# A change to a kernel

A Trainium2 kernel in Tile. Each change is traced through the code before it is run; then its result is given, and at the end why.

## The inputs

From the reference program:

~~~python
D_MODEL = 1024
BATCH = 1
SEQ = 2048
DEPTH = 1
GRID_W = 64
F32 = jnp.float32
EPS = 1e-6
HY_WIDTH = D_MODEL // 4
NA_HEAD_DIM = 64
NA_WIDTH = D_MODEL // 2
NA_HEADS = NA_WIDTH // NA_HEAD_DIM
POOL_WIDTH = D_MODEL // 4
POOL_WINDOWS = (2, 4, 8, 16)
POOL_GROUPS = len(POOL_WINDOWS)
POOL_GROUP_DIM = POOL_WIDTH // POOL_GROUPS
IN_WIDTH = 3 * HY_WIDTH + 3 * NA_WIDTH + POOL_WIDTH
SHORT_CONV = 3
FILTER_EMB = 33
FILTER_BANDS = (FILTER_EMB - 1) // 2
FILTER_HIDDEN = 64
DECAY_FAST = 0.3
DECAY_SLOW = 1.5
DECAY_TARGET = 1e-2
NA_KH_MAX = 8
NA_KW = 16
N_EXPERTS = 16
EC_CAPACITY = 2
EXPERT_FF = 2 * D_MODEL
kernel_name = 'hybrid_hyena_natten_pool_ecmoe_encoder'
_drawn_inputs = setup_inputs
def setup_inputs(seed: int = 0) -> dict:
    key = jax.random.key(seed)
    ks = jax.random.split(key, 24)
    n = lambda k, s, sc: jax.random.normal(k, s, F32) * sc
    gain = lambda k, s: 1.0 + 0.02 * jax.random.normal(k, s, F32)
    L_ = DEPTH
    return {
        'x': jax.random.normal(ks[0], (BATCH, SEQ, D_MODEL), F32),
        'norm1_g': gain(ks[1], (L_, D_MODEL)),
        'w_in': n(ks[2], (L_, D_MODEL, IN_WIDTH), D_MODEL ** -0.5),
        'hy_short_w': n(ks[3], (L_, SHORT_CONV, 3 * HY_WIDTH), SHORT_CONV ** -0.5),
        'hy_short_b': n(ks[4], (L_, 3 * HY_WIDTH), 0.02),
        'hy_f_w1': n(ks[5], (L_, FILTER_EMB, FILTER_HIDDEN), FILTER_EMB ** -0.5),
        'hy_f_b1': n(ks[6], (L_, FILTER_HIDDEN), 0.02),
        'hy_f_w2': n(ks[7], (L_, FILTER_HIDDEN, FILTER_HIDDEN), FILTER_HIDDEN ** -0.5),
        'hy_f_b2': n(ks[8], (L_, FILTER_HIDDEN), 0.02),
        'hy_f_wout': n(ks[9], (L_, FILTER_HIDDEN, 2 * HY_WIDTH), FILTER_HIDDEN ** -0.5),
        'hy_f_freq': gain(ks[10], (L_, FILTER_HIDDEN)),
        'hy_skip': n(ks[11], (L_, HY_WIDTH), 1.0),
        'na_rpb': n(ks[12], (L_, NA_HEADS, 2 * NA_KH_MAX - 1, 2 * NA_KW - 1), 0.02),
        'pool_w': n(ks[13], (L_, POOL_GROUPS, POOL_GROUP_DIM, POOL_GROUP_DIM), POOL_GROUP_DIM ** -0.5),
        'pool_scale': 1.0 + 0.1 * jax.random.normal(ks[14], (L_, POOL_WIDTH), F32),
        'mix_norm_g': gain(ks[15], (L_, D_MODEL)),
        'w_out': n(ks[16], (L_, D_MODEL, D_MODEL), D_MODEL ** -0.5),
        'norm2_g': gain(ks[17], (L_, D_MODEL)),
        'w_router': n(ks[18], (L_, D_MODEL, N_EXPERTS), D_MODEL ** -0.5),
        'w_gate': n(ks[19], (L_, N_EXPERTS, D_MODEL, EXPERT_FF), D_MODEL ** -0.5),
        'w_up': n(ks[20], (L_, N_EXPERTS, D_MODEL, EXPERT_FF), D_MODEL ** -0.5),
        'w_down': n(ks[21], (L_, N_EXPERTS, EXPERT_FF, D_MODEL), EXPERT_FF ** -0.5),
        'final_g': gain(ks[22], (D_MODEL,)),
    }
def setup_inputs(seed=0):
    import zlib
    import numpy as np
    out = dict(_drawn_inputs(seed))
    spreads = {}
    factors = {'hy_short_b': 3.504,
     'hy_f_b1': 3.81,
     'hy_f_b2': 3.735,
     'hy_f_freq': 4.953,
     'na_rpb': 4.748,
     'mix_norm_g': 3.292,
     'norm2_g': 4.972,
     'final_g': 2.827}
    for name, (base, spread) in spreads.items():
        noise = np.random.default_rng([zlib.crc32(name.encode()), seed]).standard_normal(out[name].shape)
        drawn = base * np.exp(spread * noise) if base else spread * noise
        out[name] = __import__('jax').numpy.asarray(drawn.astype(out[name].dtype))
    for name, factor in factors.items():
        out[name] = (out[name] * factor).astype(out[name].dtype)
    return out
~~~

## The kernel

This version passes the check below. Parts that the changes do not touch are left out, as marked.

~~~python
import contextlib
import itertools
import math
import numpy as np
import concourse.bass as bass
import concourse.tile as tile
from concourse import mybir
F = mybir.dt.float32
R = mybir.dt.float32r
BF = mybir.dt.bfloat16
I32 = mybir.dt.int32
U32 = mybir.dt.uint32
AF = mybir.ActivationFunctionType
OP = mybir.AluOpType
AX = mybir.AxisListType
PSUM = bass.MemoryType.PSUM
DRAM = bass.MemoryType.DRAM
L = 2048
D = 1024
EPS = 1e-6
NE = 16
CAP = 256
FF = 2048
BIG = 1.0e30
MAGIC = 12582912.0
TWO_PI_BELOW = 6.283185
def _consts():
# ... lines 28 to 42 left out
        inv[:, 1, :, a, :] = -np.sin(tt) * (2.0 / 4096.0)
    alt = 1.0 - 2.0 * (n1 % 2)
    fwd[:, :, 0, 0, 1] = alt[:, None]
    inv[0, 1, :, 0, :] = alt[None, :] * (2.0 / 4096.0)
    c["dft_f"] = np.ascontiguousarray(fwd.reshape(128, 16, 2, 128)).astype(np.float32)
    c["dft_i"] = np.ascontiguousarray(inv.reshape(128, 16, 2, 128)).astype(np.float32)
    k2 = np.arange(16)
    ph = 2.0 * np.pi * ((n2[:, None] * k2[None, :]) % 16) / 16.0
    cs, sn = np.cos(ph), np.sin(ph)
    ph32 = 2.0 * np.pi * ((n2[:, None] * (1 + 2 * k2[None, :])) % 32) / 32.0
    c32, s32 = np.cos(ph32), np.sin(ph32)
    z = np.zeros((4, 2, 16, 2, 4, 16))
    zw = np.zeros_like(z)
    iv = np.zeros((2, 4, 16, 4, 2, 16))
    for s in range(4):
        z[s, 0, :, 0, s, :] = cs
        z[s, 1, :, 0, s, :] = sn
        z[s, 0, :, 1, s, :] = -sn
        z[s, 1, :, 1, s, :] = cs
        zw[s, :, :, 0, s, :] = -z[s, :, :, 1, s, :]
        zw[s, :, :, 1, s, :] = z[s, :, :, 0, s, :]
        iv[0, s, :, s, 0, :] = cs.T
        iv[1, s, :, s, 0, :] = -sn.T
        iv[0, s, :, s, 1, :] = sn.T
        iv[1, s, :, s, 1, :] = cs.T
    z0, zw0, iv0 = z.copy(), zw.copy(), iv.copy()
    z0[0] = 0.0
    zw0[0] = 0.0
    iv0[:, 0] = 0.0
    alt2 = 1.0 - 2.0 * (n2 % 2)
    z0[0, 0, :, 0, 0, 0] = 1.0
    z0[0, 0, :, 1, 0, 0] = alt2
    iv0[0, 0, 0, 0, 0, :] = 0.5
    iv0[1, 0, 0, 0, 0, :] = 0.5 * alt2
    for q in range(1, 8):
        z0[0, 0, :, 0, 0, q] = cs[:, q]
        z0[0, 0, :, 1, 0, q] = -sn[:, q]
        zw0[0, 0, :, 0, 0, q] = sn[:, q]
        zw0[0, 0, :, 1, 0, q] = cs[:, q]
        iv0[0, 0, q, 0, 0, :] = cs[:, q]
        iv0[1, 0, q, 0, 0, :] = -sn[:, q]
    for q in range(8):
        z0[0, 1, :, 0, 0, 8 + q] = c32[:, q]
        z0[0, 1, :, 1, 0, 8 + q] = -s32[:, q]
        zw0[0, 1, :, 0, 0, 8 + q] = s32[:, q]
        zw0[0, 1, :, 1, 0, 8 + q] = c32[:, q]
        iv0[0, 0, 8 + q, 0, 1, :] = c32[:, q]
        iv0[1, 0, 8 + q, 0, 1, :] = -s32[:, q]
    mats = [m.reshape(128, 128) for m in (z, zw, iv, z0, zw0, iv0)]
    c["dft_2"] = np.ascontiguousarray(np.stack(mats, axis=1)).astype(np.float32)
    f32 = np.float32
    t = np.linspace(0.0, 1.0, L, dtype=f32)[:, None]
    ang = (f32(2.0 * math.pi) * np.arange(L, dtype=f32)[:, None] / f32(L)).astype(f32)
    fb = np.linspace(1e-4, 15, 16, dtype=f32)[None, :]
    arg = (fb * ang).astype(f32)
    z = np.concatenate([t, np.cos(arg), -np.sin(arg)], axis=-1).astype(f32)
    rev = np.zeros(L, dtype=np.int64)
    rev[1:] = L - np.arange(1, L)
    c["feat"] = np.ascontiguousarray(np.stack([z.T, z[rev].T], axis=1))
    deltas = np.abs(np.linspace(math.log(1e-2) / 0.3, math.log(1e-2) / 1.5, 256, dtype=f32))
    dec = np.exp((-t * deltas).astype(f32)).astype(f32)
    decr = dec[rev].copy()
    decr[0] = 0.0
    dd = np.stack([dec.reshape(128, 16, 256), decr.reshape(128, 16, 256)], axis=2)
    c["decay"] = np.ascontiguousarray(dd)
    wr = np.zeros((128, 2), f32)
    edge = np.zeros((128, 2, 16), f32)
    for g, w in enumerate((2, 4, 8, 16)):
        rows = slice((g % 2) * 64, (g % 2) * 64 + 64)
        wr[rows, g // 2] = 1.0 / w
        for q in range(16):
            tt = q if q < 8 else L - 16 + q
            cnt = min(L, tt + w // 2) - max(0, tt - w // 2)
            edge[rows, g // 2, q] = f32(1.0) / f32(cnt)
    c["pool_e"] = np.concatenate([wr, edge.reshape(128, 32)], axis=1)
    p = np.arange(128)
    c["same_e"] = (p[:, None] % 16 == p[None, :] % 16).astype(f32)
    c["prev_e"] = ((p[:, None] % 16 == p[None, :] % 16) & (p[:, None] // 16 < p[None, :] // 16)).astype(f32)
    c["iota"] = np.tile(np.arange(256, dtype=f32)[None], (128, 1))
# ... lines 122 to 126 left out
def _layouts(a):
    f = np.zeros((128, 451), np.float32)
    f[0:33, 0:64] = a["hy_f_w1"][0]
    for h in range(2):
        r = slice(h * 64, h * 64 + 64)
        f[r, 64 + h * 64:128 + h * 64] = a["hy_f_w2"][0]
        f[r, 192:448] = a["hy_f_wout"][0][:, h * 256:h * 256 + 256]
        for q, n in enumerate(("hy_f_b1", "hy_f_b2", "hy_f_freq")):
            f[r, 448 + q] = a[n][0]
    g = np.zeros((128, 258), np.float32)
    for k in range(4):
        r = (k % 2) * 64
        g[r:r + 64, (k // 2) * 128 + r:(k // 2) * 128 + r + 64] = a["pool_w"][0][k]
    g[:, 256:258] = a["pool_scale"][0].reshape(2, 128).T
    h = np.zeros((128, 26), np.float32)
    h[:, 0:18] = a["hy_short_w"][0].reshape(3, 6, 128).transpose(2, 1, 0).reshape(128, 18)
    h[:, 18:24] = a["hy_short_b"][0].reshape(6, 128).T
    h[:, 24:26] = a["hy_skip"][0].reshape(2, 128).T
    rpb = a["na_rpb"][0][:, ::-1, ::-1].reshape(2, 4, 15, 31).transpose(0, 2, 1, 3)
    return {"par_f": f, "par_p": g, "par_h": h, "rpb_r": np.ascontiguousarray(rpb).reshape(120, 31)}
def _bc(ap, n, rows=128):
    return bass.AP(tensor=ap.tensor, offset=ap.offset, ap=[[0, rows], [1, n]])
class Trunk:
    def __init__(self, tc, i, o, c):
        self.tc, self.nc, self.i, self.o, self.c = tc, tc.nc, i, o, c
        self.n = 0
    def name(self, s):
        self.n += 1
        return f"{s}_{self.n}"
    def sb(self, pool, shape, tag, dt=F, bufs=None):
        kw = {} if bufs is None else {"bufs": bufs}
        return pool.tile(list(shape), dt, tag=tag, name=self.name(tag), **kw)
    def bank(self, tag, shape=(128, 512)):
        pool, bufs = self.psb[tag]
        return pool.tile(list(shape), F, tag=tag, name=self.name(tag), bufs=bufs)
    def rms(self, pool, ss, n, w):
        a = self.sb(pool, [128, w], f"rms_a{w}", bufs=2)
        self.nc.gpsimd.tensor_scalar(a, ss, 1.0 / n, EPS, op0=OP.mult, op1=OP.add)
        r = self.sb(pool, [128, w], f"rms_r{w}", bufs=2)
        self.nc.gpsimd.tensor_tensor(r, a, self.mhalf[:, 0:w], op=OP.pow)
        self.mark = self.nc.cur_bb.bb.instructions[-1]
        return r
    def split(self, hi, lo, src):
        self.nc.scalar.activation(hi, src, AF.Copy)
        self.nc.vector.tensor_tensor(lo, src, hi.bitcast(F), op=OP.subtract)
    def mm3(self, out, lh, ll, rh, rl, start, stop):
        mm = self.nc.tensor.matmul
        mm(out, lhsT=lh, rhs=rh, start=start, stop=False)
        mm(out, lhsT=lh, rhs=rl, start=False, stop=False)
        mm(out, lhsT=ll, rhs=rh, start=False, stop=stop)
    def proj(self, pool, half):
        nc, i = self.nc, self.i
        x = i["x"].rearrange("b s d -> (b s) d")
        w_in = i["w_in"][0].rearrange("(c p) n -> p c n", p=128)
        if half == 0:
            self.g1 = self.sb(pool, [128, D], "g1", bufs=1)
        hh, hl = [], []
        for ch in range(2):
            chunk = half * 2 + ch
            th = self.sb(pool, [128, 8, 512], "hT_h", R, bufs=2)
            tl = self.sb(pool, [128, 8, 512], "hT_l", R, bufs=2)
            for t in range(4):
                xt = self.sb(pool, [128, D], "x1", bufs=3)
                nc.sync.dma_start(xt, x[(chunk * 4 + t) * 128:(chunk * 4 + t + 1) * 128])
                if chunk + t == 0:
                    nc.sync.dma_start(self.g1, _bc(i["norm1_g"], D))
                sq = self.sb(pool, [128, D], "sq1", BF, bufs=1)
                ss = self.sb(pool, [128, 1], "ss1", bufs=3)
                nc.scalar.activation(sq, xt, AF.Square, accum_out=ss)
                rs = self.rms(pool, ss, D, 1)
                nc.vector.scalar_tensor_tensor(xt, xt, rs, self.g1, op0=OP.mult, op1=OP.mult)
                for q in range(2):
                    pt = self.bank("tp")
                    for d in range(4):
                        dd = q * 4 + d
                        nc.tensor.transpose(pt[:, d * 128:(d + 1) * 128], xt[:, dd * 128:(dd + 1) * 128], self.ident)
                    pv = pt.rearrange("p (d t) -> p d t", d=4)
                    self.split(th[:, q * 4:q * 4 + 4, t * 128:(t + 1) * 128],
                               tl[:, q * 4:q * 4 + 4, t * 128:(t + 1) * 128], pv)
            hh.append(th)
            hl.append(tl)
        for s in (9, 0, 1, 2, 5, 6, 7, 8, 3, 4):
            if s == 3:
                rows = slice(half * 16, half * 16 + 16)
                for k, (c0, k0, nk) in enumerate(self.CB):
                    nc.gpsimd.dma_start(self.Vc[k][rows], self.Vd.rearrange("(r c) n -> r c n", c=64)[rows, k0:k0 + nk])
            wh, wl = [], []
            for q in range(2):
                raw = self.sb(pool, [128, 4, 256], "w1_r", bufs=2)
                nc.sync.dma_start(raw, w_in[:, q * 4:q * 4 + 4, s * 256:(s + 1) * 256])
                h = self.sb(pool, [128, 4, 256], "w1_h", R, bufs=4)
                l = self.sb(pool, [128, 4, 256], "w1_l", R, bufs=4)
                self.split(h, l, raw)
                wh += [h[:, d] for d in range(4)]
                wl += [l[:, d] for d in range(4)]
            for ch in range(2):
                chunk = half * 2 + ch
                for m in range(2):
                    pt = self.bank("mm")
                    if s in (7, 8):
                        for t2 in range(2):
                            sl = slice((m * 2 + t2) * 128, (m * 2 + t2 + 1) * 128)
                            for d in range(8):
                                self.mm3(pt[:, t2 * 256:(t2 + 1) * 256], hh[ch][:, d, sl], hl[ch][:, d, sl],
                                         wh[d], wl[d], d == 0, d == 7)
                        ev = self.sb(pool, [128, 2, 256], "e2", bufs=6)
                        nc.scalar.activation(ev, pt.rearrange("p (a b) -> p a b", a=2), AF.Copy)
                        t0 = (chunk * 4 + m * 2) * 128
                        dst = self.Vd[t0:t0 + 256, (s - 7) * 256:(s - 6) * 256]
                        nc.scalar.dma_start(dst.rearrange("(a p) n -> p a n", p=128), ev)
                        yield s
                        continue
                    for d in range(8):
                        self.mm3(pt, wh[d][:, m * 128:(m + 1) * 128], wl[d][:, m * 128:(m + 1) * 128],
                                 hh[ch][:, d, :], hl[ch][:, d, :], d == 0, d == 7)
                    tok = slice(chunk * 512, chunk * 512 + 512)
                    if s in (3, 4):
# ... lines 244 to 251 left out
                        for eng, dst, src in ((nc.scalar, self.QHd, qh), (nc.gpsimd, self.QLd, ql)):
                            eng.dma_start(dst[r0:r0 + 128, tok].bitcast(F), src.rearrange("p b r c -> p (b r c)").bitcast(F))
                    elif s in (5, 6):
                        kh = self.sb(pool, [128, 512], "e2", R, bufs=6)
                        kl = self.sb(pool, [128, 512], "e2", R, bufs=6)
                        self.split(kh, kl, pt)
                        r0 = (s - 5) * 256 + m * 128
                        nc.scalar.dma_start(self.KHd[r0:r0 + 128, tok].bitcast(F), kh.bitcast(F))
                        nc.gpsimd.dma_start(self.KLd[r0:r0 + 128, tok].bitcast(F), kl.bitcast(F))
                    else:
                        ev = self.sb(pool, [128, 512], "e2", bufs=6)
                        nc.scalar.activation(ev, pt, AF.Copy)
                        r0 = (s if s < 3 else 3) * 256 + m * 128
                        nc.scalar.dma_start(self.Ud[r0:r0 + 128, tok], ev)
                    yield s
    def filt(self, pool):
        nc, i, c = self.nc, self.i, self.c
        sb = lambda shape, tag, dt=F, bufs=1: self.sb(pool, shape, tag, dt, bufs)
        t2 = lambda shape=(128, 512): sb(shape, "t2", F, 8)
        t4 = lambda shape: sb(shape, "t4", F, 5)
        pf = sb([128, 451], "f_par")
        nc.gpsimd.dma_start(pf, c["par_f"])
        nc.gpsimd.dma_start(self.d2, c["dft_2"])
        w1, w2, wo = pf[0:33, 0:64], pf[:, 64:192], pf[:, 192:448]
        par = sb([128, 4], "fpar")
        nc.vector.tensor_copy(par[:, 0:3], pf[:, 448:451])
        nc.vector.tensor_scalar(par[:, 3:4], par[:, 2:3], 1.0 / (2.0 * math.pi), None, op0=OP.mult)
        def sine(out, src, b):
            u, k, r = t2(), t2(), t2()
            nc.vector.tensor_scalar(u, src, par[:, b:b + 1], par[:, 3:4], op0=OP.add, op1=OP.mult)
            nc.vector.tensor_scalar(k, u, MAGIC, None, op0=OP.add)
            nc.vector.scalar_tensor_tensor(r, k, MAGIC, u, op0=OP.subtract, op1=OP.subtract, reverse1=True)
            nc.scalar.activation(out, r, AF.Sin, scale=TWO_PI_BELOW)
# ... lines 285 to 321 left out
        for g4 in range(8):
# ... lines 323 to 334 left out
    def to_groups(self, ev, dst, a, n0, pa):
        self.nc.scalar.activation(ev, pa, AF.Copy)
        v = dst.rearrange("(a g) (r n) c -> a (g r) n c", a=2, n=16)
        self.nc.scalar.dma_start(v[a, :, n0:n0 + 2, :], ev)
    def hyena(self, pool):
        nc, i, c = self.nc, self.i, self.c
        sb = lambda shape, tag, dt=F, bufs=1: self.sb(pool, shape, tag, dt, bufs)
        t2 = lambda: sb([128, 2, 256], "t2", F, 4)
        t4 = lambda shape: sb(shape, "t4", F, 5)
        ph = sb([128, 26], "hy_par")
        nc.gpsimd.dma_start(ph, c["par_h"])
        sw = ph[:, 0:18].rearrange("p (t k) -> p t k", k=3)
        sbias, skip = ph[:, 18:24], ph[:, 24:26]
        N = 1024
        def conv(t, y, part):
            u = t4([128, N + 2])
            a = part * N
            lo, hi = max(a - 1, 0), min(a + N + 1, L)
            if part == 0:
                nc.gpsimd.memset(u[:, 0:1], 0.0)
            else:
                nc.gpsimd.memset(u[:, N + 1:N + 2], 0.0)
            nc.gpsimd.dma_start(u[:, lo - a + 1:hi - a + 1], self.Ud[t * 128:(t + 1) * 128, lo:hi])
            nc.scalar.activation(y, u[:, 1:N + 1], AF.Identity, scale=sw[:, t, 1:2], bias=sbias[:, t:t + 1])
            nc.vector.scalar_tensor_tensor(y, u[:, 0:N], sw[:, t, 0:1], y, op0=OP.mult, op1=OP.add)
            nc.vector.scalar_tensor_tensor(y, u[:, 2:N + 2], sw[:, t, 2:3], y, op0=OP.mult, op1=OP.add)
        zs = [sb([128, L], f"hy_z{h}") for h in range(2)]
        zt = [sb([128, 8, 256], "hy_zt", F, 2) for q in range(2)]
        for h in range(2):
            z = zs[h]
            for part in range(2):
                zp = z[:, part * N:part * N + N]
                x1 = t4([128, N])
                conv(2 + h, x1, part)
                conv(4 + h, zp, part)
# ... lines 370 to 372 left out
            for q in range(4):
                pt = self.bank("fl", (128, 4, 128))
                for e in range(4):
                    nc.tensor.transpose(pt[:, e, :], zv[:, q * 4 + e, :], self.ident)
                nc.scalar.activation(zt[q // 2][:, (q % 2) * 4:(q % 2) * 4 + 4, h * 128:h * 128 + 128], pt, AF.Copy)
            yield
        for q in range(8):
# ... lines 380 to 382 left out
            for a in range(2):
                pa = self.bank("fl", (128, 2, 256))
                for e in range(2):
                    nn = n0 + e
                    nc.tensor.matmul(pa[:, e, :], lhsT=fm[:, e, a, :], rhs=zt[nn // 8][:, nn % 8, :], start=True, stop=True)
                self.to_groups(t2(), self.Zd, a, n0, pa)
            yield
        for g4 in range(8):
            gr = slice(g4 * 4, g4 * 4 + 4)
            at = t4([128, 4, 256])
            nc.gpsimd.dma_start(at, self.Zd[gr].rearrange("g p n -> p g n"))
            h1 = t4([128, 4, 256])
            h2 = t4([128, 4, 256])
            src = self.Hd[gr].rearrange("g p n -> p g n")
            nc.gpsimd.dma_start(h1[0:64], src[0:64])
            if g4:
                nc.gpsimd.dma_start(h1[64:128], src[0:64])
            else:
                nc.gpsimd.dma_start(h1[64:128, 1:4], src[0:64, 1:4])
                nc.gpsimd.dma_start(h1[65:128, 0], src[1:64, 0])
                nc.gpsimd.dma_start(h1[64:65, 0], src[64:65, 0])
            for q in range(2):
                nc.gpsimd.dma_start(h2[q * 64:q * 64 + 64], src[64:128])
            for g2 in range(2):
                gs = slice(g2 * 2, g2 * 2 + 2)
                pz = self.bank("fl", (128, 2, 256))
                for e in range(2):
                    k = 3 if g4 * 4 + g2 * 2 + e == 0 else 0
                    nc.tensor.matmul(pz[:, e, :], lhsT=self.d2[:, k, :], rhs=at[:, g2 * 2 + e, :], start=True, stop=True)
                y1 = t2()
                nc.vector.tensor_tensor(y1, pz, h1[:, gs], op=OP.mult)
                pw = self.bank("fl", (128, 2, 256))
                for e in range(2):
                    k = 3 if g4 * 4 + g2 * 2 + e == 0 else 0
                    nc.tensor.matmul(pw[:, e, :], lhsT=self.d2[:, k + 1, :], rhs=at[:, g2 * 2 + e, :], start=True, stop=True)
                y2 = t2()
                nc.vector.tensor_tensor(y2, pw, h2[:, gs], op=OP.mult)
                nc.vector.tensor_tensor(y1, y1, y2, op=OP.add)
                pb = self.bank("fl", (128, 2, 256))
                for e in range(2):
                    k = 5 if g4 * 4 + g2 * 2 + e == 0 else 2
                    nc.tensor.matmul(pb[:, e, :], lhsT=self.d2[:, k, :], rhs=y1[:, e, :], start=True, stop=True)
                bt = t2()
                nc.scalar.activation(bt, pb, AF.Copy)
                g0 = g4 * 4 + g2 * 2
                nc.scalar.dma_start(self.Bd[g0:g0 + 2].rearrange("g p n -> p g n"), bt)
                yield
        x0 = []
        for h in range(2):
            x = sb([128, L], "hy_zt", F, 2)
            for part in range(2):
                conv(h, x[:, part * N:part * N + N], part)
            x0.append(x)
            yield
        bv = self.Bd.rearrange("(a g) (r n) c -> (g r) a n c", a=2, n=16)
        for q in range(8):
            gi = sb([128, 2, 2, 128], "f_dft", F, 2)
            nc.gpsimd.dma_start(gi, c["dft_i"][:, q * 2:q * 2 + 2])
            bt = t4([128, 2, 2, 256])
            nc.gpsimd.dma_start(bt, bv[:, :, q * 2:q * 2 + 2, :])
            py = self.bank("fl", (128, 2, 2, 128))
            for h in range(2):
                for e in range(2):
                    for a in range(2):
                        nc.tensor.matmul(py[:, h, e, :], lhsT=bt[:, a, e, h * 128:h * 128 + 128], rhs=gi[:, e, a, :],
                                         start=a == 0, stop=a == 1)
            for h in range(2):
                zv = zs[h].rearrange("p (a b) -> p b a", b=16)[:, q * 2:q * 2 + 2, :]
                nc.vector.scalar_tensor_tensor(zv, zv, skip[:, h:h + 1], py[:, h], op0=OP.mult, op1=OP.add)
            yield
        for h in range(2):
            nc.gpsimd.tensor_tensor(x0[h], x0[h], zs[h], op=OP.mult)
            nc.gpsimd.dma_start(self.Yhd[h * 128:(h + 1) * 128, :], x0[h])
            yield
    def pooling(self, pool):
        nc, i, c = self.nc, self.i, self.c
        sb = lambda shape, tag, dt=F, bufs=1: self.sb(pool, shape, tag, dt, bufs)
        pp_ = sb([128, 258], "po_par")
        nc.gpsimd.dma_start(pp_, c["par_p"])
        pw = pp_[:, 0:256].rearrange("p (h n) -> p h n", h=2)
        scale = pp_[:, 256:258]
        pe = sb([128, 34], "po_e")
        nc.gpsimd.dma_start(pe, c["pool_e"])
        wr = pe[:, 0:2]
        we = pe[:, 2:34].rearrange("p (h n) -> p h n", h=2)
        N = 512
        W = N + 16
        add = lambda o, a, b: nc.vector.tensor_tensor(o, a, b, op=OP.add)
        for q in range(4):
            for h in range(2):
                u = sb([128, W], "po_u", F, 2)
                lo, hi = max(q * N - 8, 0), min(q * N + N + 8, L)
                if q == 0:
                    nc.gpsimd.memset(u[:, 0:8], 0.0)
                if q == 3:
                    nc.gpsimd.memset(u[:, W - 8:W], 0.0)
                nc.gpsimd.dma_start(u[:, lo - q * N + 8:hi - q * N + 8], self.Ud[768 + h * 128:768 + (h + 1) * 128, lo:hi])
                a = sb([128, W], "po_a", F, 2)
                b = sb([128, W], "po_b", F, 2)
                add(a[:, 1:W], u[:, 0:W - 1], u[:, 1:W])
                if h == 0:
                    nc.gpsimd.tensor_copy(b[0:64, 8:N + 8], a[0:64, 8:N + 8])
                    add(b[64:128, 8:N + 8], a[64:128, 7:N + 7], a[64:128, 9:N + 9])
                else:
                    add(b[:, 2:W - 1], a[:, 1:W - 2], a[:, 3:W])
                    add(a[:, 4:W - 3], b[:, 2:W - 5], b[:, 6:W - 1])
                    nc.gpsimd.tensor_copy(b[0:64, 8:N + 8], a[0:64, 8:N + 8])
                    add(b[64:128, 8:N + 8], a[64:128, 4:N + 4], a[64:128, 12:N + 12])
                d = sb([128, N], "po_d", F, 2)
                nc.vector.scalar_tensor_tensor(d, b[:, 8:N + 8], wr[:, h:h + 1], u[:, 8:N + 8], op0=OP.mult, op1=OP.subtract)
                if q in (0, 3):
                    p = 0 if q == 0 else N - 8
                    e = sb([128, 8], "po_t", F, 2)
                    nc.vector.tensor_tensor(e, b[:, 8 + p:16 + p], we[:, h, (8 if p else 0):(16 if p else 8)], op=OP.mult)
                    nc.vector.tensor_tensor(d[:, p:p + 8], e, u[:, 8 + p:16 + p], op=OP.subtract)
                pp = self.bank("fl")
                nc.tensor.matmul(pp, lhsT=pw[:, h, :], rhs=d, start=True, stop=True)
                y = sb([128, N], "po_y", F, 2)
                nc.scalar.activation(y, pp, AF.Copy, scale=scale[:, h:h + 1])
                nc.scalar.dma_start(self.Ypd[h * 128:(h + 1) * 128, q * N:(q + 1) * N], y)
                yield
    CB = ((0, 0, 24), (16, 8, 32), (32, 24, 32), (48, 40, 24))
    RB = ((0, 0, 11), (8, 4, 15), (16, 12, 15), (24, 20, 12))
    def bias_tables(self, pool):
        nc = self.nc
        big = self.sb(pool, [128, 704], "t4", bufs=5)
        nc.gpsimd.memset(big, BIG)
        neg = self.sb(pool, [120, 31], "b_n")
        nc.sync.dma_start(neg, self.c["rpb_r"])
        nc.gpsimd.tensor_scalar(neg, neg, -1.0, None, op0=OP.mult)
        nc.sync.dma_start(self.Nd, neg)
        cols = (((0, 9, 8, 0, 0, 1), (9, 7, 7, -1, 8, 0)), ((0, 16, 16, -1, 8, 0),), ((0, 9, 8, -1, 8, 0), (9, 7, 0, 0, 9, 1)))
        for k, cb in enumerate((0, 1, 3)):
            nk = self.CB[cb][2]
            nc.sync.dma_start(self.Cd[k].rearrange("q (x r) c -> (q x) (r c)", x=8), big[:, 0:15 * nk])
            yield
            for h in range(2):
                dst = self.Ce[k].rearrange("v q (x r) -> (v q x) r", x=4)[h * 512:h * 512 + 512]
                nc.sync.dma_start(dst.rearrange("(p x) r -> p x r", x=4),
                                  big[:, None, 0:22 * nk].to_broadcast([128, 4, 22 * nk]))
                yield
        for k, cb in enumerate((0, 1, 3)):
            nk = self.CB[cb][2]
            dst, src = self.Cd[k], self.Nd
            for q0, n, w, ws, d, ds in cols[k]:
                nc.sync.dma_start(
                    bass.AP(tensor=dst.tensor, offset=dst.offset + q0 * 120 * nk + w, ap=[[120 * nk + ws, n], [nk, 120], [1, 16]]),
                    bass.AP(tensor=src.tensor, offset=src.offset + d, ap=[[ds, n], [31, 120], [1, 16]]))
            yield
        for k, cb in enumerate((0, 1, 3)):
            nk = self.CB[cb][2]
            src = self.Cd[k]
            nc.sync.dma_start(self.Ce[k][:, :, 28 * nk:60 * nk],
                              bass.AP(tensor=src.tensor, offset=src.offset, ap=[[4 * nk, 8], [60 * nk, 32], [1, 32 * nk]]))
            yield
    def load_bias(self, tb, hg, rb, cb):
        k = (0, 1, 1, 2)[cb]
        nkr, nk = self.RB[rb][2], self.CB[cb][2]
        src = self.Ce[k]
        parts = (((0, 5, 0, 1, 0, 0), (5, 3, 4, 0, 1, 1)), ((0, 8, 4, 0, 0, 1),), ((0, 8, 4, 0, 0, 1),),
                 ((0, 5, 4, 0, 0, 1), (5, 3, 5, 1, 4, 0)))[rb]
        for q0, n, v, vs, a, as_ in parts:
            self.nc.sync.dma_start(
                tb[q0 * 16:(q0 + n) * 16, 0:4 * nkr * nk],
                bass.AP(tensor=src.tensor, offset=src.offset + (v * 32 + hg) * 88 * nk + (15 - nkr + a) * 4 * nk,
                        ap=[[vs * 32 * 88 * nk + as_ * 4 * nk, n], [2 * 88 * nk, 16], [1, 4 * nkr * nk]]))
    def attention(self, kpool, get_pool):
        nc = self.nc
        kb = lambda shape, tag, dt=F, bufs=1: self.sb(kpool, shape, tag, dt, bufs)
        sb = lambda shape, tag, dt=F, bufs=1: self.sb(pool, shape, tag, dt, bufs)
        kst = kb([128, 4, L], "at_k", R)
        pool = mark = None
# ... lines 555 to 655 left out
        sb = lambda shape, tag, dt=F, bufs=1: self.sb(pool, shape, tag, dt, bufs)
        gm = sb([128, 8], "wo_gm")
        nc.gpsimd.dma_start(gm, i["mix_norm_g"][0].rearrange("(c p) -> p c", p=128))
        wh = sb([128, 8, D], "wo_h", R)
        wl = sb([128, 8, D], "wo_l", R)
# ... lines 661 to 679 left out
        sb = lambda shape, tag, dt=F, bufs=1: self.sb(pool, shape, tag, dt, bufs)
# ... lines 681 to 683 left out
        g2 = sb([128, D], "wo_g")
        nc.scalar.dma_start(g2, _bc(i["norm2_g"][0], D))
        wh, wl = self.wo
# ... lines 687 to 770 left out
        sb = lambda shape, tag, dt=F, bufs=1: self.sb(pool, shape, tag, dt, bufs)
# ... lines 772 to 832 left out
        sb = lambda shape, tag, dt=F, bufs=1: self.sb(pool, shape, tag, dt, bufs)
# ... lines 834 to 847 left out
        def weights(src):
            raw = sb(list(src.shape), "mo_raw", F, 3)
            nc.sync.dma_start(raw, src)
            h = sb(list(src.shape), "mo_wh", R, 3)
            l = sb(list(src.shape), "mo_wl", R, 3)
            self.split(h, l, raw)
            return h, l
# ... lines 855 to 942 left out
    def final_norm(self, pool, y, x, gf):
        ss = self.sb(pool, [128, 1], "fn_ss", bufs=2)
        self.nc.scalar.activation(y, x, AF.Square, accum_out=ss)
        rs = self.rms(pool, ss, D, 1)
        self.nc.vector.scalar_tensor_tensor(y, x, rs, gf, op0=OP.mult, op1=OP.mult)
    def final_all(self, pool, gf, out):
        for t in range(16):
            rows = slice(t * 128, t * 128 + 128)
            x = self.sb(pool, [128, D], "mo_xa", bufs=2)
            self.nc.sync.dma_start(x, self.Acc[rows])
            y = self.sb(pool, [128, D], "mo_y", bufs=2)
            self.final_norm(pool, y, x, gf)
            self.nc.sync.dma_start(out[rows], y)
    def run(self, stages=("all",), dbg=None):
        tc, nc = self.tc, self.nc
        from contextlib import ExitStack
        with ExitStack() as st:
            pool = lambda name, **k: st.enter_context(tc.tile_pool(name=name, bufs=1, **k))
            dr = pool("dram", space=DRAM)
            cp = pool("consts")
            dt = lambda n, s, d=F: dr.tile(list(s), d, name=n)
            self.Ud = dt("Ud", [1024, L])
            self.Vd = dt("Vd", [L, 512])
            self.Vc = [dt(f"Vc{k}", [32, cb[2], 512]) for k, cb in enumerate(self.CB)]
            self.QHd, self.QLd, self.KHd, self.KLd = [dt(n, [512, L], R) for n in ("QHd", "QLd", "KHd", "KLd")]
            self.Fd, self.Hd, self.Zd, self.Bd = [dt(n, [32, 128, 256]) for n in ("Fd", "Hd", "Zd", "Bd")]
            self.Yhd, self.Ypd = [dt(n, [256, L]) for n in ("Yhd", "Ypd")]
            self.Yad = dt("Yad", [512, L])
            self.Cd = [dt(f"Cd{k}", [16, 120, n]) for k, n in enumerate((24, 32, 24))]
            self.Nd = dt("Nd", [120, 31])
            self.Acc = dt("Acc", [L, D])
            self.Hr = dt("Hr", [L, D + NE])
            self.ident = cp.tile([128, 128], F, name="ident")
            nc.sync.dma_start(self.ident, self.c["ident"])
            self.ones = cp.tile([128, 1], F, name="ones")
            nc.vector.memset(self.ones, 1.0)
            self.mhalf = cp.tile([128, 16], F, name="mhalf")
            nc.vector.memset(self.mhalf, -0.5)
            self.aff = cp.tile([128, 256], F, name="aff")
            self.slot = cp.tile([128, 256], F, name="slot")
            self.d2 = cp.tile([128, 6, 128], F, name="d2")
            self.Ce = [dt(f"Ce{k}", [8, 32, 88 * n]) for k, n in enumerate((24, 32, 24))]
            def psum(name, **bufs):
                p = tc.alloc_tile_pool(name=name, bufs=1, space=PSUM, reuse_waits="tile")
                self.psb.update({k: (p, v) for k, v in bufs.items()})
                return p
            def sbuf(name, side):
                return tc.alloc_tile_pool(name=name, bufs=1, side=side, reuse_waits="tile")
            def steps(gen, n=None):
                for _ in gen:
                    if n is not None:
                        n -= 1
                        if n == 0:
                            return True
                return False
            self.psb = {}
            left, right = "left", "right"
            psf = psum("psum_f", fl=2)
            psa = psum("psum_a", mm=4, tp=2)
            proj = sbuf("proj", left)
            fpool = sbuf("filt", right)
            side = itertools.chain(self.filt(fpool), self.bias_tables(fpool))
            mark = None
            for _ in self.proj(proj, 0):
                mark = mark or self.mark
                with tc.issue_after(mark):
                    steps(side, 1)
            steps(side)
            fpool.release()
            side = hy = at = kpool = None
            for s in self.proj(proj, 1):
                if s == 0 and side is None:
                    ppool = sbuf("pool", right)
                    side = self.pooling(ppool)
                if s < 3:
                    steps(side, 1)
                elif s == 5 and hy is None:
                    steps(side)
                    ppool.release()
                    hpool = sbuf("hyena", right)
                    hy = self.hyena(hpool)
                if hy is not None and kpool is None and not steps(hy, 3):
                    hpool.release()
                    kpool = sbuf("attnk", right)
            psa.release()
            psf.release()
            psa = psum("psum_b", s=3, tp=3, o=2)
            pools = {}
            def left_pools():
                proj.release()
                pools["wo"] = sbuf("wo", left)
                pools["attn"] = sbuf("attn", left)
                return pools["attn"]
            at = self.attention(kpool, left_pools)
            n = 0
            for _ in at:
                n += 1
                if n == 2:
                    wo = self.load_wo(pools["wo"])
                elif n > 2 and n % 6 == 0:
                    with tc.issue_after(self.mark_act), tc.issue_after(self.mark_dve):
                        steps(wo, 1)
            steps(wo)
            psa.release()
            kpool.release()
            pools["attn"].release()
            psa = psum("psum_c", mm=4, tp=2, s=1, o=1)
            opool = sbuf("outp", right)
            steps(self.out_proj(opool))
            opool.release()
            pools["wo"].release()
            tpool = sbuf("topk", right)
            self.top_tokens(tpool)
            psa.release()
            psa = psum("psum_d", mm=6, tp=2)
            epool = sbuf("moe", left)
            self.experts(epool)
            epool.release()
            tpool.release()
            psa.release()
_INS = ["x", "norm1_g", "w_in", "hy_short_w", "hy_short_b", "hy_f_w1", "hy_f_b1", "hy_f_w2", "hy_f_b2",
        "hy_f_wout", "hy_f_freq", "hy_skip", "na_rpb", "pool_w", "pool_scale", "mix_norm_g", "w_out",
        "norm2_g", "w_router", "w_gate", "w_up", "w_down", "final_g"]
def kernel(**inputs):
    import concourse.bacc as _bacc
    import concourse.tile as _tile
    from concourse.bass_utils import run_bass_kernel_spmd as _run
    nc = _bacc.Bacc("TRN2", target_bir_lowering=False, num_devices=1)
    arrays, i, c = {}, {}, {}
    for n in _INS:
        a = np.ascontiguousarray(inputs[n])
        arrays[f"in_{n}"] = a
        i[n] = nc.dram_tensor(f"in_{n}", a.shape, mybir.dt.from_np(a.dtype), kind="ExternalInput").ap()
    arrays.update({f"c_{n}": a for n, a in (_consts() | _layouts(inputs)).items()})
    for n in [n[2:] for n in arrays if n.startswith("c_")]:
        a = arrays[f"c_{n}"]
        c[n] = nc.dram_tensor(f"c_{n}", a.shape, mybir.dt.from_np(a.dtype), kind="ExternalInput").ap()
    o = nc.dram_tensor("out_0", (1, L, D), F, kind="ExternalOutput").ap()
# ... lines 1081 to 1085 left out
~~~

## The check

Each version is built for the chip and then run in the instruction-level simulator with its race detector on. The run must end, and the outputs must be finite and agree with the reference within bounds. A version can fail by a data race, a semaphore race, a deadlock, NaN or inf, wrong values, a read of memory that it has not written, or a refusal by the build. The simulator fills memory that was never written with NaN and refuses most reads of bytes that still belong to an earlier tile. Tile gives a tile its slot at its first write; tiles of one tag take their slots in the order in which the code first writes them, while other ready work may be reordered; a deadlock over slots is found when the kernel is built.

## Change 1, to the kernel above

~~~diff
--- before.py
+++ after.py
@@ -52,22 +52,18 @@
     ph32 = 2.0 * np.pi * ((n2[:, None] * (1 + 2 * k2[None, :])) % 32) / 32.0
     c32, s32 = np.cos(ph32), np.sin(ph32)
     z = np.zeros((4, 2, 16, 2, 4, 16))
-    zw = np.zeros_like(z)
     iv = np.zeros((2, 4, 16, 4, 2, 16))
     for s in range(4):
         z[s, 0, :, 0, s, :] = cs
         z[s, 1, :, 0, s, :] = sn
         z[s, 0, :, 1, s, :] = -sn
         z[s, 1, :, 1, s, :] = cs
-        zw[s, :, :, 0, s, :] = -z[s, :, :, 1, s, :]
-        zw[s, :, :, 1, s, :] = z[s, :, :, 0, s, :]
         iv[0, s, :, s, 0, :] = cs.T
         iv[1, s, :, s, 0, :] = -sn.T
         iv[0, s, :, s, 1, :] = sn.T
         iv[1, s, :, s, 1, :] = cs.T
-    z0, zw0, iv0 = z.copy(), zw.copy(), iv.copy()
+    z0, iv0 = z.copy(), iv.copy()
     z0[0] = 0.0
-    zw0[0] = 0.0
     iv0[:, 0] = 0.0
     alt2 = 1.0 - 2.0 * (n2 % 2)
     z0[0, 0, :, 0, 0, 0] = 1.0
@@ -77,18 +73,17 @@
     for q in range(1, 8):
         z0[0, 0, :, 0, 0, q] = cs[:, q]
         z0[0, 0, :, 1, 0, q] = -sn[:, q]
-        zw0[0, 0, :, 0, 0, q] = sn[:, q]
-        zw0[0, 0, :, 1, 0, q] = cs[:, q]
         iv0[0, 0, q, 0, 0, :] = cs[:, q]
         iv0[1, 0, q, 0, 0, :] = -sn[:, q]
     for q in range(8):
         z0[0, 1, :, 0, 0, 8 + q] = c32[:, q]
         z0[0, 1, :, 1, 0, 8 + q] = -s32[:, q]
-        zw0[0, 1, :, 0, 0, 8 + q] = s32[:, q]
-        zw0[0, 1, :, 1, 0, 8 + q] = c32[:, q]
         iv0[0, 0, 8 + q, 0, 1, :] = c32[:, q]
         iv0[1, 0, 8 + q, 0, 1, :] = -s32[:, q]
-    mats = [m.reshape(128, 128) for m in (z, zw, iv, z0, zw0, iv0)]
+    iw = np.stack([iv[1], -iv[0]])
+    iw0 = np.stack([iv0[1], -iv0[0]])
+    iw0[:, 0, 0] = 0.0
+    mats = [m.reshape(128, 128) for m in (z, iw, iv, z0, iw0, iv0)]
     c["dft_2"] = np.ascontiguousarray(np.stack(mats, axis=1)).astype(np.float32)
     f32 = np.float32
     t = np.linspace(0.0, 1.0, L, dtype=f32)[:, None]
@@ -205,22 +200,26 @@
                                tl[:, q * 4:q * 4 + 4, t * 128:(t + 1) * 128], pv)
             hh.append(th)
             hl.append(tl)
-        for s in (9, 0, 1, 2, 5, 6, 7, 8, 3, 4):
-            if s == 3:
+        for pair in ((0, 1), (2, 9), (5, 6), (7, 8), (3, 4)):
+            if pair[0] == 3:
                 rows = slice(half * 16, half * 16 + 16)
                 for k, (c0, k0, nk) in enumerate(self.CB):
                     nc.gpsimd.dma_start(self.Vc[k][rows], self.Vd.rearrange("(r c) n -> r c n", c=64)[rows, k0:k0 + nk])
-            wh, wl = [], []
-            for q in range(2):
-                raw = self.sb(pool, [128, 4, 256], "w1_r", bufs=2)
-                nc.sync.dma_start(raw, w_in[:, q * 4:q * 4 + 4, s * 256:(s + 1) * 256])
-                h = self.sb(pool, [128, 4, 256], "w1_h", R, bufs=4)
-                l = self.sb(pool, [128, 4, 256], "w1_l", R, bufs=4)
-                self.split(h, l, raw)
-                wh += [h[:, d] for d in range(4)]
-                wl += [l[:, d] for d in range(4)]
-            for ch in range(2):
+            w = {}
+            for s in pair:
+                wh, wl = [], []
+                for q in range(2):
+                    raw = self.sb(pool, [128, 4, 256], "w1_r", bufs=2)
+                    nc.sync.dma_start(raw, w_in[:, q * 4:q * 4 + 4, s * 256:(s + 1) * 256])
+                    h = self.sb(pool, [128, 4, 256], "w1_h", R, bufs=4)
+                    l = self.sb(pool, [128, 4, 256], "w1_l", R, bufs=4)
+                    self.split(h, l, raw)
+                    wh += [h[:, d] for d in range(4)]
+                    wl += [l[:, d] for d in range(4)]
+                w[s] = wh, wl
+            for ch, s in itertools.product(range(2), pair):
                 chunk = half * 2 + ch
+                wh, wl = w[s]
                 for m in range(2):
                     pt = self.bank("mm")
                     if s in (7, 8):
@@ -394,34 +393,30 @@
             h1 = t4([128, 4, 256])
             h2 = t4([128, 4, 256])
             src = self.Hd[gr].rearrange("g p n -> p g n")
-            nc.gpsimd.dma_start(h1[0:64], src[0:64])
+            nc.sync.dma_start(h1[0:64], src[0:64])
             if g4:
-                nc.gpsimd.dma_start(h1[64:128], src[0:64])
+                nc.sync.dma_start(h1[64:128], src[0:64])
             else:
-                nc.gpsimd.dma_start(h1[64:128, 1:4], src[0:64, 1:4])
-                nc.gpsimd.dma_start(h1[65:128, 0], src[1:64, 0])
-                nc.gpsimd.dma_start(h1[64:65, 0], src[64:65, 0])
+                nc.sync.dma_start(h1[64:128, 1:4], src[0:64, 1:4])
+                nc.sync.dma_start(h1[65:128, 0], src[1:64, 0])
+                nc.sync.dma_start(h1[64:65, 0], src[64:65, 0])
             for q in range(2):
-                nc.gpsimd.dma_start(h2[q * 64:q * 64 + 64], src[64:128])
+                nc.sync.dma_start(h2[q * 64:q * 64 + 64], src[64:128])
             for g2 in range(2):
                 gs = slice(g2 * 2, g2 * 2 + 2)
+                first = [g4 * 4 + g2 * 2 + e == 0 for e in range(2)]
                 pz = self.bank("fl", (128, 2, 256))
                 for e in range(2):
-                    k = 3 if g4 * 4 + g2 * 2 + e == 0 else 0
-                    nc.tensor.matmul(pz[:, e, :], lhsT=self.d2[:, k, :], rhs=at[:, g2 * 2 + e, :], start=True, stop=True)
-                y1 = t2()
+                    nc.tensor.matmul(pz[:, e, :], lhsT=self.d2[:, 3 if first[e] else 0, :], rhs=at[:, g2 * 2 + e, :],
+                                     start=True, stop=True)
+                y1, y2 = t2(), t2()
                 nc.vector.tensor_tensor(y1, pz, h1[:, gs], op=OP.mult)
-                pw = self.bank("fl", (128, 2, 256))
+                nc.vector.tensor_tensor(y2, pz, h2[:, gs], op=OP.mult)
+                pb = self.bank("tp", (128, 2, 256))
                 for e in range(2):
-                    k = 3 if g4 * 4 + g2 * 2 + e == 0 else 0
-                    nc.tensor.matmul(pw[:, e, :], lhsT=self.d2[:, k + 1, :], rhs=at[:, g2 * 2 + e, :], start=True, stop=True)
-                y2 = t2()
-                nc.vector.tensor_tensor(y2, pw, h2[:, gs], op=OP.mult)
-                nc.vector.tensor_tensor(y1, y1, y2, op=OP.add)
-                pb = self.bank("fl", (128, 2, 256))
-                for e in range(2):
-                    k = 5 if g4 * 4 + g2 * 2 + e == 0 else 2
-                    nc.tensor.matmul(pb[:, e, :], lhsT=self.d2[:, k, :], rhs=y1[:, e, :], start=True, stop=True)
+                    k = 4 if first[e] else 1
+                    nc.tensor.matmul(pb[:, e, :], lhsT=self.d2[:, k + 1, :], rhs=y1[:, e, :], start=True, stop=False)
+                    nc.tensor.matmul(pb[:, e, :], lhsT=self.d2[:, k, :], rhs=y2[:, e, :], start=False, stop=True)
                 bt = t2()
                 nc.scalar.activation(bt, pb, AF.Copy)
                 g0 = g4 * 4 + g2 * 2
@@ -457,6 +452,8 @@
     def pooling(self, pool):
         nc, i, c = self.nc, self.i, self.c
         sb = lambda shape, tag, dt=F, bufs=1: self.sb(pool, shape, tag, dt, bufs)
+        t2 = lambda shape: sb(shape, "t2", F, 4)
+        t4 = lambda shape: sb(shape, "t4", F, 5)
         pp_ = sb([128, 258], "po_par")
         nc.gpsimd.dma_start(pp_, c["par_p"])
         pw = pp_[:, 0:256].rearrange("p (h n) -> p h n", h=2)
@@ -470,15 +467,15 @@
         add = lambda o, a, b: nc.vector.tensor_tensor(o, a, b, op=OP.add)
         for q in range(4):
             for h in range(2):
-                u = sb([128, W], "po_u", F, 2)
+                u = t4([128, W])
                 lo, hi = max(q * N - 8, 0), min(q * N + N + 8, L)
                 if q == 0:
                     nc.gpsimd.memset(u[:, 0:8], 0.0)
                 if q == 3:
                     nc.gpsimd.memset(u[:, W - 8:W], 0.0)
                 nc.gpsimd.dma_start(u[:, lo - q * N + 8:hi - q * N + 8], self.Ud[768 + h * 128:768 + (h + 1) * 128, lo:hi])
-                a = sb([128, W], "po_a", F, 2)
-                b = sb([128, W], "po_b", F, 2)
+                a = t4([128, W])
+                b = t4([128, W])
                 add(a[:, 1:W], u[:, 0:W - 1], u[:, 1:W])
                 if h == 0:
                     nc.gpsimd.tensor_copy(b[0:64, 8:N + 8], a[0:64, 8:N + 8])
@@ -488,7 +485,7 @@
                     add(a[:, 4:W - 3], b[:, 2:W - 5], b[:, 6:W - 1])
                     nc.gpsimd.tensor_copy(b[0:64, 8:N + 8], a[0:64, 8:N + 8])
                     add(b[64:128, 8:N + 8], a[64:128, 4:N + 4], a[64:128, 12:N + 12])
-                d = sb([128, N], "po_d", F, 2)
+                d = t2([128, N])
                 nc.vector.scalar_tensor_tensor(d, b[:, 8:N + 8], wr[:, h:h + 1], u[:, 8:N + 8], op0=OP.mult, op1=OP.subtract)
                 if q in (0, 3):
                     p = 0 if q == 0 else N - 8
@@ -497,7 +494,7 @@
                     nc.vector.tensor_tensor(d[:, p:p + 8], e, u[:, 8 + p:16 + p], op=OP.subtract)
                 pp = self.bank("fl")
                 nc.tensor.matmul(pp, lhsT=pw[:, h, :], rhs=d, start=True, stop=True)
-                y = sb([128, N], "po_y", F, 2)
+                y = t2([128, N])
                 nc.scalar.activation(y, pp, AF.Copy, scale=scale[:, h:h + 1])
                 nc.scalar.dma_start(self.Ypd[h * 128:(h + 1) * 128, q * N:(q + 1) * N], y)
                 yield
@@ -1001,26 +998,22 @@
             psa = psum("psum_a", mm=4, tp=2)
             proj = sbuf("proj", left)
             fpool = sbuf("filt", right)
-            side = itertools.chain(self.filt(fpool), self.bias_tables(fpool))
+            side, bias = self.filt(fpool), self.bias_tables(fpool)
             mark = None
-            for _ in self.proj(proj, 0):
+            for n, _ in enumerate(self.proj(proj, 0)):
                 mark = mark or self.mark
                 with tc.issue_after(mark):
                     steps(side, 1)
+                    if n % 2:
+                        steps(bias, 1)
             steps(side)
+            steps(bias)
             fpool.release()
-            side = hy = at = kpool = None
+            hy = at = kpool = None
             for s in self.proj(proj, 1):
-                if s == 0 and side is None:
-                    ppool = sbuf("pool", right)
-                    side = self.pooling(ppool)
-                if s < 3:
-                    steps(side, 1)
-                elif s == 5 and hy is None:
-                    steps(side)
-                    ppool.release()
+                if s == 9 and hy is None:
                     hpool = sbuf("hyena", right)
-                    hy = self.hyena(hpool)
+                    hy = itertools.chain(self.hyena(hpool), self.pooling(hpool))
                 if hy is not None and kpool is None and not steps(hy, 3):
                     hpool.release()
                     kpool = sbuf("attnk", right)
~~~

### Trace

1. The diff in order.
 - `_consts`: `zw`, `zw0` go; `iw`, `iw0` take places 1 and 4 of `c["dft_2"]`, loaded into `self.d2`.
 - `proj`: the order of `s` becomes `((0, 1), (2, 9), (5, 6), (7, 8), (3, 4))`, with two weight sets alive (`w1_h`, `w1_l`, 4 slots each) and the loop `itertools.product(range(2), pair)`.
 - `hyena`, `g4` loop: `h1`, `h2` loads move to `nc.sync`; `pw` goes; `pb` moves to tag `tp` and accumulates two products.
 - `pooling`: `u`, `a`, `b` use tag `t4`; `d`, `y` use `t2`.
 - `run`: `bias_tables` is interleaved with `filt`; `hyena` starts at `s == 9` and `pooling` is chained behind it in `hpool`.

2. Are the matrices equivalent? The old code formed iv^T(h1·(z^T at) + h2·(zw^T at)). `zw` gives (-v1, v0) where `z` gives (v0, v1). Both halves of `h2` hold `src[64:128]`, so the swap commutes with the product by `h2`. Then iv[0]·(-v1) + iv[1]·v0 gives rows (iv[1], -iv[0]), which is `np.stack([iv[1], -iv[0]])`. For group 0, the old `zw0` had zero columns at s=0, q=0; `iw0[:, 0, 0] = 0.0` zeroes the same two rows. For q=1..7, `zw0` was (sn, cs) against `z0` (cs, -sn), the same swap; q=8..15 does likewise with s32, c32. Shape (2,4,16,4,2,16) gives 128 by 128. Indices: `first` gives k=4, so `y1` takes `d2` 5 (`iv0`) and `y2` takes 4 (`iw0`); otherwise 2 and 1. The algebra holds. Whether `filt` uses places 1 or 4 of `d2` is in left-out lines.

3. Do the two accumulations in `pb` spoil each other? The tile is 2·256·4 = 2048 bytes, one bank. The sequence is e=0 start, e=0 add, e=1 start, e=1 add. The Trainium skill's PSUM page says that a `first_mm` clears bits over the whole bank in the written quadrants, while data stays. So e=1's start is harmless once e=0's add has been done. Could e=1's start be issued while e=0's add waits for `y2`? Tile keeps queue order between two TensorE instructions on one bank of a tensor, and matmuls complete in program order. That closes it. Each VectorE product has one PSUM input, which is legal.

4. Is `tp` available to `hyena`? `psum_a` lives until after `proj(1)`, and all transposes of `proj` are traced before its first yield. Two slots rotate: `pb` is read by one ScalarE copy and freed. No cycle appears.

5. Weight slots: a pair writes 2·2 = 4 tiles of `w1_h` and 4 of `w1_l`, exactly the slots. The next pair's first tile waits for matmuls of the previous pair at ch=1, which come earlier in the code. `w1_r` is freed by each `split`. This closes.

6. Space on SBUF with `hpool` beside `proj`, in bytes per partition, rounding tiles to 32. `proj`: hT 65536, x1 12288, sq1 2048, g1 4096, w1_r 8192, w1_h and w1_l 32768, e2 12288, small 224: 137440. `hpool`: t2 8192, t4 5·4128 = 20640, z 16384, zt 16384, f_dft 4096, hy_par 128, then po_par 1056, po_e 160, po_t 64: 67104. Constants: 5728. The sum is 210272 against about 208 KiB, leaving about 2,500. It fits, as far as the printed tags show.

7. `bias_tables` beside `filt`: `big` holds one of five `t4` slots for its first nine steps. Its readers are sync DMAs that need nothing from `filt` in the printed lines. How many `t4` tiles `filt` holds at once is left out, so this stays unresolved. Its 15 yields fit in the 20 odd values of n among 40, and `steps(bias)` finishes any rest.

8. When does `hyena` start, and is its source complete? `hyena` reads `self.Ud` through `conv`: rows t·128, with t=2..5 for z, so rows 256..767. Rows 512..767 come from s=2, through `self.Ud[r0:r0 + 128, tok]` with r0 = 512 + m·128. In half 1, ch=0 writes tokens 1024..1535 and ch=1 writes 1536..2047.
 The product over pair (2, 9) runs the last factor fastest: (ch0, s2), (ch0, s9), (ch1, s2), (ch1, s9). First trips of `proj(1)`: yields 1 to 8 are s=0,1 for both chunks; yields 9 and 10 are s=2, ch=0, m=0,1; yield 11 is s=9, ch=0, m=0. At yield 11, `if s == 9 and hy is None` holds, `hpool` is opened, and `steps(hy, 3)` runs in the same trip.

9. What do those three steps read? The first two steps run h=0, one part each. For part=1: a=1024, lo=1023, hi=min(2049, 2048)=2048, and `conv(4 + h, zp, part)` issues `nc.gpsimd.dma_start(u[:, 0:1025], self.Ud[512:640, 1023:2048])`. Tokens 1536..2047 of rows 512..639 are written only at yield 13 (ch=1, s=2, m=0). The fifth step, h=1 with part=1, run in trip 12, reads rows 640..767 likewise, before yield 14.

10. Does another line fill those bytes earlier or delay the read? `proj(0)` covers chunks 0 and 1, tokens 0..1023. s=9 writes rows 768..1023. `Ud` is a single DRAM tile made once, with no initial fill in the printed lines. Tile derives order from the code's order: a read traced before a write becomes a write-after-read edge, so the s=2, ch=1 store waits for the read rather than the reverse. The old code started at the first s == 5, after all 16 yields of s=9,0,1,2, which is why it was complete. Nothing closes this: 128·512 floats of `Ud` are fetched before anything writes them, for h=0 and again for h=1.

11. Correction to a possible escape: could the later steps of `hyena` repair it? `zp` is formed once from these convs, transposed into `zt`, and used for the skip term; no later reread of rows 512..767 exists. `conv(h)` for x0 reads rows 0..255, complete by yield 8.

12. Remaining places. The three-at-a-time stepping covers 42 + 8 = 50 yields in 17 trips of the 30 left, so `kpool` is opened. `pooling` comes long after s=9, ch=1 (yields 15, 16), so its `Ud` reads are complete. Per trip `pooling` takes three `t4` and two `t2` tiles of at most the tag's size. The `h1`/`h2` loads on sync read `Hd`, written by the finished `filt`.

13. Weighing. The premature `Ud` read is certain on every schedule, because tracing order alone fixes it. The unresolved slot question in `filt` is only possible, and nothing printed leads to it. The bytes fetched are never-written DRAM, filled with NaN by the simulator, so the fault should be met as a read of unwritten memory; a report of NaN downstream is the nearby alternative.

Verdict before the run: it reads memory that it has not written, or goes out of bounds (chance of passing: 3 in 100).

### Result

The version produced NaN or inf.

~~~text
NonfiniteError: Ud_60 has 65536 nan elements, 49.951219512195124%
~~~

## Trying a fix

Steps 8 to 10 found this. `Ud_60` is `self.Ud`; the 65536 NaN are 128 rows of the 512 unwritten tokens, out of 128·1025 = 131200 elements, or 49.9512 percent. `hyena` must start after pair (2, 9) has finished, hence at `s == 5`.

~~~diff
--- before.py
+++ after.py
@@ -1012,5 +1012,5 @@
             hy = at = kpool = None
             for s in self.proj(proj, 1):
-                if s == 9 and hy is None:
+                if s == 5 and hy is None:
                     hpool = sbuf("hyena", right)
                     hy = itertools.chain(self.hyena(hpool), self.pooling(hpool))
~~~

The first s=5 yield is trip 17, after all 16 yields that store `Ud`, so `hyena` and the chained `pooling` read complete rows. The 50 steps take 17 trips, ending at trip 33 of 40, so `kpool` still opens while `psum_a` lives. Pools and tags keep their sizes. The new matrices and the accumulation in `pb` have not yet been compared with the reference; steps 2 and 3 support them, but left-out `filt` lines leave some risk. Chance of passing: 91 in 100.

The patched version passed the check.

The pass confirms that starting at the first `s == 5` closes the fault; the patched version was not run on a chip. The patch cures it and gives up the earlier start of `hyena`. "must start after pair (2, 9) has finished" is false: `hyena` reads no s=9 rows, and its s=2 rows are complete at yield 14. By the same count of yields, finishing s=2 for both chunks before s=9 in `proj` would also mend it.

## Why change 1 failed

Tile derives dependencies from the order in which the code is traced, so a store traced after a load waits behind that load and cannot fill it. The kernel before the change ran s = 9, 0, 1, 2 fully before s == 5 started `hyena`.

On a chip (not run) the load would likewise precede the store and fetch stale DRAM contents, so results would be wrong.

The trace in hindsight. Steps 8 to 10 decided it.

Step 13 is false in "should be met as a read of unwritten memory": the message is a `NonfiniteError` that counts NaN in `Ud_60`, while that step named a NaN report only as the alternative and placed it downstream, not at this read; the verdict line repeats that miss. The cause it gave is the right one.

The program was built and ran, so the slot doubt of step 7, which rested on left-out lines of `filt`, and the space sum of step 6 are settled for the simulator. The doubt of step 2 about `filt` and places 1 and 4 of `d2` is settled by the patched version, whose outputs agreed with the reference. The trace named no second fault.

To carry over. When a change interleaves a producer's loop trips or moves the point at which a consumer generator starts, list by yield number which slices are stored before each of the consumer's reads is traced; starting on the next column's first trip does not mean the earlier column is complete.
